# A change to a kernel

A Trainium2 kernel in raw Bass. Each change is traced through the code before it is run; then its result is given, and at the end why.

## The inputs

From the reference program:

~~~python
D_MODEL = 1024
BATCH = 1
SEQ = 256
DEPTH = 1
SC_WIDTH = D_MODEL // 4
SC_GROUPS = 4
SC_KERNEL = 3
SB_HEAD_DIM = 64
SB_HEADS = (D_MODEL // 4) // SB_HEAD_DIM
SB_WIDTH = SB_HEADS * SB_HEAD_DIM
SB_BLOCK = 128
SSM_INNER = D_MODEL // 2
SSM_HEAD_DIM = 64
SSM_HEADS = SSM_INNER // SSM_HEAD_DIM
SSM_GROUPS = 2
SSM_STATE = 64
SSM_CONV = 4
SSM_CHUNK = 256
SSM_CONV_DIM = SSM_INNER + 2 * SSM_GROUPS * SSM_STATE
N_BRANCH = 3
FFN_HIDDEN = -(-8 * D_MODEL // (3 * 256)) * 256
NORM_EPS = 1e-6
N_MOD = 6
PROJ_SIZES = (SC_WIDTH, SC_WIDTH, SC_WIDTH,
              SB_WIDTH, SB_WIDTH, SB_WIDTH,
              SSM_INNER, SSM_CONV_DIM, SSM_HEADS,
              D_MODEL, D_MODEL, D_MODEL)
IN_PROJ = sum(PROJ_SIZES)
MIX_WIDTH = D_MODEL
ATTN_WIDTH = MIX_WIDTH // 2
POOL_WIDTH = MIX_WIDTH - ATTN_WIDTH
N_HEADS = 8
HEAD_DIM = ATTN_WIDTH // N_HEADS
DILATED_BRANCHES = ((128, 1), (512, 4), (2048, 16))
MAX_SPAN = 2048
Q_BLOCK = 128
POOL_WINDOWS = (2, 4, 8, 16)
def setup_inputs(seed=0):
    out = dict(first_inputs(seed))
    for name, value in second_inputs(seed + 1).items():
        if name != "x":
            out[name + "_2"] = value
    return out
def setup_inputs(seed=0):
    import zlib
    import numpy as np
    out = dict(_drawn_inputs(seed))
    spreads = {}
    factors = {'ssm_conv_b': 8.0,
     'ssm_d': 6.394,
     'ssm_norm_w': 4.662,
     'b_ada_2': 5.412,
     'norm1_g_2': 5.341,
     'pool_scale_2': 3.599,
     'norm2_g_2': 3.697}
    for name, (base, spread) in spreads.items():
        noise = np.random.default_rng([zlib.crc32(name.encode()), seed]).standard_normal(out[name].shape)
        drawn = base * np.exp(spread * noise) if base else spread * noise
        out[name] = __import__('jax').numpy.asarray(drawn.astype(out[name].dtype))
    for name, factor in factors.items():
        out[name] = (out[name] * factor).astype(out[name].dtype)
    return out
~~~

## The kernel

This version passes the check below. Parts that the changes do not touch are left out, as marked.

~~~python
from collections import deque
from contextlib import ExitStack
import numpy as np
import concourse.bass as bass
from concourse import mybir
ALU = mybir.AluOpType
ACT = mybir.ActivationFunctionType
F32 = mybir.dt.float32
F32R = mybir.dt.float32r
U32 = mybir.dt.uint32
X = mybir.AxisListType.X
P = 128
D = 1024
T = 256
NT = T // P
KC = D // P
UNIT = 2048
RING = 3
FB = 22
PAIRS = FB // 2
# ... lines 21 to 31 left out
ORDER = [("xbc", j) for j in range(3)] + [("sc", j) for j in range(3)] + [("qk", 0), ("qk", 1), ("v", 0)]
ORDER += [("z", 0), ("z", 1)] + [("gl", j) for j in range(12)]
ORDER += [("br", j) for j in range(4)] + [("wo", j) for j in range(4)]
ORDER += [("gu", 0), ("gu", 1)]
for _i in range(1, PAIRS):
    ORDER += [("gu", 2 * _i), ("dn", _i - 1), ("gu", 2 * _i + 1)]
ORDER += [("dn", PAIRS - 1)]
ORDER += [("qk2", j) for j in range(4)] + [("u2", 0), ("u2", 1), ("v2", 0), ("v2", 1)]
ORDER += [("wo2", j) for j in (1, 3, 0, 2)] + [("wq", j) for j in range(8)]
AT = {name: n for n, name in enumerate(ORDER)}
UNITS = len(ORDER)
SPLIT0 = AT["gu", 0]
SPLITS = AT["wo2", 1] - SPLIT0
# ... lines 45 to 47 left out
MOD_FRONT = 28
MOD_READS = [8, 20, 24, 48]
def DONE(kind, j):
    return AT[kind, j] + 1
# ... lines 52 to 65 left out
for _name, _n in (("c", 8), ("c2", 8), ("mod_b", 96), ("g_pre_mix", 8), ("g_pre_ffn", 8), ("g_post_mix", 8),
                  ("g_post_ffn", 8), ("norm1", 8), ("norm2", 8), ("ssm_b", 6), ("ssm_w", 24), ("sc_w", 6),
                  ("ssm_norm", 4), ("pool_scale", 4), ("ssm_d", 4), ("dt_b", 8), ("a_log", 8),
                  ("ident", P), ("tri", P), ("ones", P), ("suffix", P), ("w_dt", 64),
# ... lines 70 to 75 left out
def build(nc, stream, mod_w, small, x, band, final_g, experts, out):
    with ExitStack() as ctx:
# ... lines 78 to 107 left out
        diag = sb("diag", D)
# ... lines 109 to 113 left out
        cols = sb("cols", 64)
        stat = sb("stat", 64)
        dtb = sb("dtb", 192)
        ps = ctx.enter_context(nc.psum_tensor("ps", [P, 8, 512], F32))
        BM, BX = 2, 7
# ... lines 119 to 125 left out
        def c_(name, a=0, b=None):
            lo, hi = SMALL[name]
            return sm[:, lo + a:(hi if b is None else lo + b)]
        slot = [cut(ring, s * UNIT, UNIT) for s in range(RING)]
        gates = cut(gate_area, 0, 24, T)
        scratch_at, held_at = SMALL["suffix"][0], SMALL["count"][1] - UNIT
        query_w = [cut(mod_ring, n * UNIT, UNIT) for n in range(2)] + [cut(gate_area, n * UNIT, UNIT) for n in range(3)]
        query_w += [sm[:, held_at:held_at + UNIT], cut(areaA, 6144, UNIT), cut(areaB, 6144, UNIT)]
        row = ([cut(areaB, r * UNIT, UNIT) for r in range(3)] + slot + [spare[:, :]]
               + [query_w[0], mT_flat[:, :]] + query_w[1:] + [hT_flat[:, :]])
        def mod_place(m):
            if 2 <= m < 5:
                return cut(gate_area, (m - 2) * UNIT, UNIT)
            if 5 <= m < MOD_EARLY:
                return cut(areaB, (m - 5) * UNIT, UNIT)
            return cut(mod_ring, (m % 2) * UNIT, UNIT)
        def early_bank(j):
            return (BM, BX, BM, BM)[j]
# ... lines 144 to 150 stand in the diff
            return mod_in[m % 2], 16 * ((m - MOD_EARLY) // 2 + 1)
        xbc_raw = cut(areaA, 0, 6, T + 3)
        xbc = cut(areaA, 1554, 6, T)
        sc = cut(areaA, 3090, 6, T)
        cx = cut(areaA, 4626, 2, T + 2)
        ya = cut(areaA, 5142, 2, T)
        qk = cut(areaA, 5654, 4, T)
        v1 = cut(areaA, 6678, NT, T)
        zg = cut(areaA, 7190, 4, T)
        sbl = cut(areaB, 0, 4, 384)
        sba = cut(areaB, 1536, 4, 384)
        decay = cut(areaB, 3072, 8, 384)
        a_rep = cut(areaB, 6144, 16, P)
        x_tok = cut(areaB, 8192, NT, 512)
        yb = cut(areaB, 9216, 2, T)
        yc = cut(areaB, 0, 4, T)
# ... lines 167 to 174 left out
        qk2 = cut(areaA, 0, 8, T)
# ... lines 176 to 183 left out
        diag2 = mod_sum[:, 4 * T:4 * T + D]
# ... lines 185 to 192 left out
        final_row = diag[:, :]
# ... lines 194 to 220 left out
        diag_ready, row_mm, row_ready = sem("diag_ready"), sem("row_mm"), sem("row_ready")
# ... lines 222 to 234 left out
        silu_done, hid_ready, hid_step = sem("silu_done"), sem("hid_ready"), sem("hid_step")
# ... lines 236 to 252 left out
        mod_in = [sem("mod_in0"), sem("mod_in1")]
        mod_early_in = [sem(f"mod_early_in{n}") for n in range(MOD_EARLY)]
        mod_summed, mod_used, mod_read = sem("mod_summed"), sem("mod_used"), sem("mod_read")
# ... lines 256 to 258 left out
        class Steps:
            def __init__(self, eng, s):
                self.eng, self.s, self.n = eng, s, 0
            def __call__(self, ins):
                ins.then_inc(self.s, 1)
# ... lines 264 to 268 left out
        def _(sp):
            n_c, n_late = SMALL["c2"][1], SMALL["pool_w"][0]
            sp.dma_start(sm[:, 0:n_c], small[:, 0:n_c]).then_inc(c_in, 16)
            def load_pair(j):
                for m in (2 * j, 2 * j + 1):
                    sp.dma_start(mod_place(m), mod_w[m]).then_inc(mod_arrived(m)[0], 16)
# ... lines 275 to 286 left out
            def load(i, s, split):
                if split:
                    sp.wait_ge(lo_dve, RING * i + (s - RING + 1 - SPLIT0))
                    sp.wait_ge(lo_pool, RING * i + (s - RING + 1 - SPLIT0))
                else:
                    sp.wait_ge(unit_done, RING * i + (s - RING + 1))
                sp.dma_start(slot[s], stream[bass.ds(RING * i + s, 1)].rearrange("o p n -> p (o n)"))\
                    .then_inc(w_in[s], 16)
            edge, edge2 = (SPLIT0 + RING) // RING, (SPLIT0 + SPLITS + RING) // RING
            with sp.Fori(1, edge) as i:
                for s in range(RING):
                    load(i, s, False)
            for s in range(RING):
                load(edge, s, RING * edge + s >= SPLIT0 + RING)
            with sp.Fori(edge + 1, edge2) as i:
                for s in range(RING):
                    load(i, s, True)
            assert RING * edge2 == SPLIT0 + SPLITS + RING
            def load_query(h):
                sp.dma_start(query_w[h], stream[AT["wq", h]]).then_inc(query_in[h], 16)
            sp.dma_start(spare[:, :], stream[AT["wo2", 2]]).then_inc(wo2_in, 16)
            sp.wait_ge(mod_summed, MODS)
# ... lines 309 to 325 left out
        def _(pe):
            mm = nc.tensor.matmul
            def arrived(kind, j):
                u = AT[kind, j]
# ... lines 330 to 337 left out
            def mod_sum_over_partitions(m, columns=None):
                for b in range(2):
                    if m < MOD_EARLY and not columns:
                        at = 8 * (m % 2) + 2 * (m // 2) + b
                        o = ps[:, early_bank(m // 2), at:at + 1]
                    else:
                        o = columns[b] if columns else ps[:, BM, 2 * m + b:2 * m + b + 1]
                    at = T * sum_place(m) + b * P
                    last = mm(o, mod_sum[:, at:at + P], c_("ones", 0, 1),
                              start=True, stop=True)
                last.then_inc(mod_used, 1)
            def mod_units(*ms):
                for m in ms:
                    pe.wait_ge(mod_summed, m + 1)
                    if m in MOD_READS:
                        pe.wait_ge(mod_read, MOD_EARLY // 2 + MOD_READS.index(m))
                    elif m in (4, 6):
                        pe.wait_ge(mod_read, (1, 3)[m // 2 - 2])
                    mod_sum_over_partitions(m)
            def gemm_T(w, bank, rhs, new=None):
                for b in range(2):
                    for k in range(KC):
# ... lines 360 to 362 left out
                        last = mm(ps[:, bank, b * T:(b + 1) * T], w[:, at:at + P], rhs[:, k, :],
                                  start=(k == 0), stop=(k == KC - 1))
                return last
            def parts(kind, j):
                u = AT[kind, j]
                pe.wait_ge(lo_dve, u - SPLIT0 + 1)
                pe.wait_ge(lo_pool, u - SPLIT0 + 1)
# ... lines 370 to 375 left out
            def gemm3_T(w, bank):
                for b in range(2):
                    for k in range(KC):
                        at = (b * KC + k) * P
                        last = mm3(ps[:, bank, b * T:(b + 1) * T], [v[:, at:at + P] for v in w],
# ... lines 381 to 388 left out
                return n % 2
            def proj_T(kind, j):
                w = arrived(kind, j)
                gemm_T(w, bank_free(), hT).then_inc(unit_done, 1)
            def transposes(n):
                for t in range(NT):
                    pe.wait_ge(xn_ready, NT * n + t + 1)
                    for k in range(KC):
                        last = nc.tensor.transpose(ps[:, B3 + k // 2, (k % 2) * T + t * P:(k % 2) * T + (t + 1) * P],
                                                   xn[:, t, k * P:(k + 1) * P], c_("ident"))
                        if t == NT - 1 and k % 2:
                            last.then_inc(x_T, 1)
            def hT_chunk(n, k):
                if n == 0:
                    pe.wait_ge(hT_act, k + 1)
                elif k >= 4:
# ... lines 405 to 415 stand in the diff
                    broadcast_half(n, h)
            def wide(kind, j, lhs):
                w = arrived(kind, j)
                bank = B3 + 2 * (j // 2)
                for t in range(NT):
                    for k in range(4):
                        kk = 4 * (j % 2) + k
                        last = mm(ps[:, bank + t, :], lhs[:, kk, t * P:(t + 1) * P], w[:, 512 * k:512 * k + 512],
                                  start=(kk == 0), stop=(kk == KC - 1))
                last.then_inc(unit_done, 1)
            pe.wait_ge(small_in, 16)
            mod_units(0, 1)
            transposes(0)
            def xbc_part(j, *ks):
                w = arrived("xbc", j)
                for b in range(2):
                    for k in ks:
                        pe.wait_ge(hT_act, k + 1)
                        at = (b * KC + k) * P
                        last = mm(ps[:, (0, 1, BX)[j], b * T:(b + 1) * T], w[:, at:at + P], hT[:, k, :],
# ... lines 436 to 439 left out
            mod_units(2, 3)
            xbc_part(0, 2, 3)
            mod_units(4, 5)
# ... lines 443 to 445 left out
            mod_units(6, 7)
# ... lines 447 to 454 left out
            for t in range(NT):
                for k in range(KC):
                    last = mm(ps[:, BX, 8 * t:8 * t + 8], hT[:, k, t * P:(t + 1) * P],
# ... lines 458 to 464 left out
            bank = bank_free()
            for t in range(NT):
                for k in range(KC):
                    last = mm(ps[:, bank, t * T:(t + 1) * T], hT[:, k, t * P:(t + 1) * P], w[:, k * T:(k + 1) * T],
# ... lines 469 to 483 left out
            for j in range(12):
                proj_T("gl", j)
                if j in (0, 3, 10):
                    mod_units(*range(8 + 4 * (0, 3, 10).index(j), 12 + 4 * (0, 3, 10).index(j)))
                if j == 2:
                    pe.wait_ge(sb_lk, 1)
                    for h in range(4):
                        sb_scores(h, 0, False)
                        mm(ps[:, B3 + h, P:T], c_("ones"), sbl[:, h, T:T + P], start=False, stop=False)
# ... lines 493 to 496 left out
                if j in (3, 4):
# ... lines 498 to 501 left out
                    for b in range(4):
                        last = nc.tensor.transpose(ps[:, BX, b * P:(b + 1) * P], xbc[:, b, t * P:(t + 1) * P],
                                                   c_("ident"))
                    last.then_inc(xs_T, 1)
                if j == 5:
                    pe.wait_ge(a_ready, 1)
                    pe.wait_ge(x_tok_ready, NT)
                    acs = ps[:, BX, 0:16]
                    mm(acs[:, 0:8], c_("tri"), dtb[:, 16:24], start=True, stop=True)
                    mm(acs[:, 8:16], c_("ones"), dtb[:, 16:24], start=True, stop=False)
                    mm(acs[:, 8:16], c_("tri"), dtb[:, 24:32], start=False, stop=True).then_inc(acs_col_mm, 1)
                if j == 6:
# ... lines 514 to 516 left out
                    for h in range(4):
                        r = slice(64 * (h % 2), 64 * (h % 2) + 64)
                        o = ps[r, BX, (h // 2) * T:(h // 2) * T + T]
# ... lines 520 to 548 left out
                if j == 9:
                    pe.wait_ge(ysq_ready, 1)
                    pe.wait_ge(sb_y, 1)
                    for g in range(2):
                        for b in range(2):
                            last = mm(ps[:, BX, g * T:(g + 1) * T], c_("ones"), ysq[:, 2 * g + b, :], start=(b == 0),
# ... lines 555 to 577 left out
            broadcast_half(0, 0)
            wide("wo", 1, mT)
            broadcast_half(0, 1)
# ... lines 581 to 599 left out
            mod_units(*range(20, 24))
            tile_transposes(1, 1)
            def gate_up(j, bank):
                gemm3_T(parts("gu", j), bank).then_inc(unit_done, 1)
# ... lines 604 to 614 left out
                        last.then_inc(y_tile, 1)
                last.then_inc(unit_done, 1)
            def first_two(kind, new):
                both = (parts(kind, 0), parts(kind, 1))
                for k in (0, 4, 1, 5, 2, 6, 3, 7):
                    hT_chunk(new, k)
                    for j, w in enumerate(both):
                        for b in range(2):
                            at = (b * KC + k) * P
                            last = mm3(ps[:, j, b * T:(b + 1) * T], [v[:, at:at + P] for v in w],
                                       [v[:, k, :] for v in hT_parts], k == 0 and b == 0, k == KC - 1,
                                       skip_group_check=True)
                        if k == KC - 1:
                            last.then_inc(unit_done, 1)
            first_two("gu", 1)
            pe.wait_ge(hid_ready, 1)
            gate_up(2, 0)
# ... lines 632 to 637 stand in the diff
                    u0 = AT["gu", 4] + n
                    pe.wait_ge(lo_dve, 3 * i + (u0 - SPLIT0 + 1 - 6))
                    pe.wait_ge(lo_pool, 3 * i + (u0 - SPLIT0 + 1 - 6))
                    return w_hi[u0 % RING], w_lo[u0 % RING]
                w = parts_of(0)
# ... lines 643 to 662 stand in the diff
                pe.wait_ge(evac, 23 + j - 1)
                gemm3_T(w, j % 2).then_inc(unit_done, 1)
            def token_part(kind, j, t, bank):
                w = parts(kind, j)
                for k in range(4):
                    kk = 4 * j + k
                    last = mm3(ps[:, bank, :], [v[:, kk, t * P:(t + 1) * P] for v in hT_parts],
                               [v[:, 512 * k:512 * k + 512] for v in w], kk == 0, kk == KC - 1)
                return last
            def att_scores(b):
                pe.wait_ge(evac, 27)
                if b:
                    pe.wait_ge(at_read, b)
                for n in range(4):
                    h = 4 * b + n
                    r = slice(64 * (h % 2), 64 * (h % 2) + 64)
                    q, k = qk2[r, h // 2, :], qk2[r, 4 + h // 2, :]
# ... lines 680 to 695 left out
            def att_values(b):
# ... lines 697 to 701 left out
                for n in range(4):
                    h = 4 * b + n
                    r = slice(64 * (h % 2), 64 * (h % 2) + 64)
                    o = ps[r, BX, (n // 2) * T:(n // 2) * T + T]
# ... lines 706 to 715 left out
            broadcast_half(2, 0)
            att_scores(1)
            broadcast_half(2, 1)
            pe.wait_ge(mod_read, MOD_EARLY // 2 + 3)
            token_part("v2", 0, 0, BM)
# ... lines 721 to 728 left out
            pe.wait_ge(row_ready, 6)
            token_part("v2", 0, 1, BX).then_inc(unit_done, 1)
# ... lines 731 to 736 left out
            token_part("v2", 1, 0, BM)
            token_part("v2", 1, 1, BX).then_inc(unit_done, 1)
# ... lines 739 to 778 left out
            def first_scores(t):
                for p in range(2):
                    last = mm(ps[:, BM, (2 * t + p) * P:(2 * t + p + 1) * P],
# ... lines 782 to 789 left out
            broadcast_half(3, 0)
            wo2_part(2, 1).then_inc(unit_done, 1)
            broadcast_half(3, 1)
            broadcast_half(4, 0)
            broadcast_half(4, 1)
# ... lines 795 to 799 left out
            def sub_scores(h):
                pe.wait_ge(evac, 31 + h + 1)
                if h in (1, 3):
                    pe.wait_ge(row_ready, 10 if h == 1 else 12)
                if h >= 2:
                    pe.wait_ge(s_ready, h - 1)
                for t in range(NT):
                    for p in range(2):
                        last = mm(ps[:, (BM, BX)[h % 2], (2 * t + p) * P:(2 * t + p + 1) * P],
# ... lines 809 to 829 left out
            for h in range(1, HEADS):
# ... lines 831 to 834 left out
                if h == 3:
                    pe.wait_ge(s_ready, 2)
                    broadcast_half(5, 0)
                    expert_sums(n, n + 3)
                    broadcast_half(5, 1)
# ... lines 840 to 846 left out
        def _(act):
# ... lines 848 to 874 left out
            def hT_part(n):
                for k in range(KC if n == 0 else 4):
                    act.wait_ge(x_T, KC // 2 * n + (k // 2 + 1 if n == 0 else 2 * (k // 4) + 2))
                    src = transposed(n, k)
                    act.wait_ge(col_ready, 2 * (k // 2) + 2 if n == 0 else (8, 10, 11, 15)[n])
                    scale, bias = (cols[:, c + k:c + k + 1] for c in (16 * n, 16 * n + 8))
                    A(by_tile(hT[:, k, :]), src, ACT.Identity, scale=scale, bias=bias).then_inc(hT_act, 1)
                    if n in (1, 2):
                        A(by_tile(hT_h[:, k, :]), src, ACT.Identity, scale=scale, bias=bias).then_inc(hTh_act, 1)
            def hT_tile(t):
                act.wait_ge(col_ready, 15)
                for k in range(KC):
                    act.wait_ge(x_T, KC // 2 * (3 + t) + 2 * (k // 4) + 2)
                    A(hT[:, k, t * P:(t + 1) * P], ps[:, B3 + t + 2 * (k // 4), (k % 4) * P:(k % 4 + 1) * P],
                      ACT.Identity, scale=cols[:, 48 + k:49 + k], bias=cols[:, 56 + k:57 + k]).then_inc(hT_act, 1)
            def copy_out(kind, j, dst, func=ACT.Identity, scale=1.0, bank=0, w=512):
                act.wait_ge(unit_done, DONE(kind, j))
                src = ps[:, bank, :].rearrange("p (b t) -> p b t", b=2)
                A(dst, src, func, scale=scale).then_inc(evac, 1)
            def split_hi(u, i=0):
                act.wait_ge(w_in[u % RING], i * 16 + 16 * (u // RING + 1))
# ... lines 896 to 904 stand in the diff
            gate_halves = [gate_row[:, 0:512], gate_row[:, 512:1024]]
            act.wait_ge(c_in, 16)
            A(cols[:, 48:64], c_("c", 0, 16), ACT.Silu).then_inc(c_silu, 1)
            act.wait_ge(x_in, 16)
            squares(0, [x_sb[:, t, :] for t in range(NT)], [xn[:, t, :] for t in range(NT)])
            square_root(0, 2)
            act.wait_ge(small_in, 16)
            A(dtb[:, 32:40], c_("a_log"), ACT.Exp).then_inc(a_exp, 1)
            hT_part(0)
            n = 0
            for j in range(3):
                copy_out("xbc", j, xbc_raw[:, 2 * j:2 * j + 2, 3:], bank=(0, 1, BX)[j])
                n += 1
            for j in range(3):
                copy_out("sc", j, sc[:, 2 * j:2 * j + 2, :], bank=n % 2)
                n += 1
# ... lines 921 to 924 left out
            for j in range(2):
                copy_out("qk", j, qk[:, 2 * j:2 * j + 2, :], scale=(0.125 if j == 0 else 1.0), bank=n % 2)
                n += 1
            copy_out("v", 0, v1, bank=n % 2)
# ... lines 929 to 939 left out
            for j in range(2):
                copy_out("z", j, zg[:, 2 * j:2 * j + 2, :], func=ACT.Silu, bank=n % 2)
                n += 1
            for j in range(12):
                copy_out("gl", j, gates[:, 2 * j:2 * j + 2, :], func=ACT.Sigmoid, bank=n % 2)
                n += 1
                if j in (3, 4):
                    act.wait_ge(xs_T, j - 2)
                    A(x_tok[:, j - 3, :], ps[:, BX, :], ACT.Identity).then_inc(x_tok_ready, 1)
# ... lines 949 to 951 left out
                if j == 6:
                    act.wait_ge(sb_out, 1)
                    A(yb, ps[:, BX, :].rearrange("p (b t) -> p b t", b=2), ACT.Identity).then_inc(sb_y, 1)
# ... lines 955 to 962 left out
            row_copy(0, gate_halves)
            act.wait_ge(merged, 4)
            split_hi(SPLIT0)
            A(stat[:, 46:47], c_("ones", 0, 1), ACT.Sqrt)
# ... lines 967 to 978 left out
            x_square_root(1, 1)
            split_hi(SPLIT0 + 1)
            hT_part(1)
            split_hi(SPLIT0 + 2)
            for f in range(2):
                act.wait_ge(unit_done, DONE("gu", f))
                A(sg[:, f, :], ps[:, f, 0:T], ACT.Silu).then_inc(silu_done, 1)
                split_hi(SPLIT0 + 3 + f)
            with act.Fori(1, PAIRS) as i:
                for f in range(2):
                    act.wait_ge(unit_done, 3 * i + (AT["gu", 2 + f] - 3 + 1))
                    act.wait_ge(hid_ready, 2 * i + (f - 1))
                    A(sg[:, f, :], ps[:, f, 0:T], ACT.Silu).then_inc(silu_done, 1)
                    if f == 0:
                        split_hi(SPLIT0 + 5 - 3, i)
                        split_hi(SPLIT0 + 6 - 3, i)
# ... lines 995 to 1001 stand in the diff
                y_square(2, 0, b)
            y_square_root(2, 0)
            act.wait_ge(unit_done, DONE("dn", PAIRS - 1))
            for b in range(2):
                y_square(2, 1, b)
            y_square_root(2, 1)
            x_squares(2, 0)
            x_squares(2, 1)
            x_square_root(2, 0)
            x_square_root(2, 1)
            split_hi(AT["qk2", 2])
            hT_part(2)
            for j in range(4):
                copy_out("qk2", j, qk2[:, 2 * j:2 * j + 2, :], bank=j % 2)
                split_hi(AT["qk2", 3] + j)
            split_hi(AT["v2", 1])
            def token_major(kind, dst, banks):
                act.wait_ge(unit_done, DONE(kind, 1))
                for t in range(NT):
                    A(dst[:, t, :], ps[:, banks[t], :], ACT.Identity).then_inc(evac, 1)
# ... lines 1022 to 1027 left out
            def pT_copy(b):
# ... lines 1029 to 1032 left out
                A(pT, flat_ps[:, at:at + 1536].rearrange("p (a b) -> p a b", a=4), ACT.Identity).then_inc(at_pT, 1)
            def o_copy(b):
                act.wait_ge(at_pv, b + 1)
                A(mT[:, 2 * b:2 * b + 2, :], ps[:, BX, :].rearrange("p (b t) -> p b t", b=2), ACT.Identity)\
# ... lines 1037 to 1041 left out
            row_copy(2, gate_halves)
            att_exp(1)
            act.wait_ge(pool_mm, 1)
            A(pooled, flat_ps[:, 0:1024].rearrange("p (a b) -> p a b", a=4), ACT.Identity).then_inc(pool_ev, 1)
            pT_copy(0)
            act.wait_ge(pool_out, 1)
            for g in range(4):
                A(pool_T[:, g, :], flat_ps[:, g * T:(g + 1) * T], ACT.Identity,
                  scale=c_("pool_scale", g, g + 1)).then_inc(act_step if g < 3 else pool_y, 1)
            step.n += 3
            token_major("v2", v2, (BM, BX))
# ... lines 1053 to 1055 left out
            A(stat[:, 46:47], c_("ones", 0, 1), ACT.Sqrt)
# ... lines 1057 to 1064 left out
            A(cut(qh[:, 0, :], 0, 2, T)[:, :, 0:P], cut(ps[:, 0, :], 0, 2, T)[:, :, 0:P], ACT.Identity)\
                .then_inc(q_first, 1)
            act.wait_ge(s_first_mm, 1)
            A(score[0][:, 0:T], ps[:, BM, 0:T], ACT.Identity).then_inc(s_first, 1)
            row_copy(3, scale_row)
            row_copy(4, shift_row)
            def score_copy(h):
# ... lines 1072 to 1074 left out
                A(score[h], ps[:, (BM, BX)[h % 2], :], ACT.Identity).then_inc(s_ready, 1)
            def head_copy(h):
# ... lines 1077 to 1079 left out
                A(qh[:, h % 2, :], ps[:, h % 2, :], ACT.Identity).then_inc(evac, 1)
# ... lines 1081 to 1084 left out
            def weigh(n):
# ... lines 1086 to 1092 left out
                step(A(weight, weight, ACT.Identity, scale=gate_h[h % 2][:, t, n % TOPK:n % TOPK + 1]))
# ... lines 1094 to 1096 left out
                A(spread_w[n // FEW % 2][:, n % FEW, :], c_("ident"), ACT.Identity, scale=weight)\
# ... lines 1098 to 1103 left out
            A(cut(qh[:, 0, :], 0, 2, T)[:, :, P:T], cut(ps[:, 0, :], 0, 2, T)[:, :, P:T], ACT.Identity).then_inc(evac, 1)
            act.wait_ge(s_mm, 1)
            A(score[0][:, T:2 * T], ps[:, BM, T:2 * T], ACT.Identity).then_inc(s_ready, 1)
            for n in range(EXPERTS_EACH):
                if n:
                    weigh(n)
                for h in range(1, HEADS):
                    first = ROWS_BEFORE_QUERY[h]
                    if n == first + 2:
                        head_copy(h)
                        if h == 3:
                            half_copy(5, 0, gate_halves[0])
                    if h == 3 and n == first + 5:
                        half_copy(5, 1, gate_halves[1])
# ... lines 1118 to 1128 left out
            A(stat[:, 46:47], c_("ones", 0, 1), ACT.Sqrt)
# ... lines 1130 to 1136 left out
            A(xn[:, 1, 512:], y_tmp[:, 0:512], ACT.Identity, scale=stat[:, 45:46]).then_inc(last_out, 1)
# ... lines 1138 to 1140 left out
        def _(pool):
            def load_mods(m0, m1):
                with pool.Fori(m0 // 2, m1 // 2) as i:
                    for n in range(2):
                        pool.wait_ge(mod_summed, 2 * i + (n - 1))
                        pool.sem_inc(pool_go, 1)
                        pool.dma_start(cut(mod_ring, n * UNIT, UNIT),
                                       mod_w[bass.ds(2 * i + n, 1)].rearrange("o p n -> p (o n)"))\
                            .then_inc(mod_in[n], 16)
            load_mods(MOD_EARLY, MOD_FRONT + 2)
            def load_mod(m, i=0):
                pool.wait_ge(mod_summed, i * 2 + (m - 1))
                pool.sem_inc(pool_go, 1)
                pool.dma_start(cut(mod_ring, (m % 2) * UNIT, UNIT),
                               mod_w[bass.ds(i * 2 + m, 1)].rearrange("o p n -> p (o n)")).then_inc(mod_in[m % 2], 16)
            def split_lo(u, i=0):
                s = u % RING
                pool.wait_ge(hi_ready, i * RING + (u - SPLIT0 + 1))
                nc.gpsimd.tensor_tensor(w_lo[s][:, HALF:], slot[s][:, HALF:], w_hi[s][:, HALF:].bitcast(F32),
                                        ALU.subtract).then_inc(lo_pool, 1)
            def hT_split(n):
                for m, k in enumerate(range(4)):
                    pool.wait_ge(hTh_act, 4 * (n - 1) + m + 1)
                    nc.gpsimd.tensor_tensor(hT_l[:, k, :], hT[:, k, :], hT_h[:, k, :].bitcast(F32),
                                            ALU.subtract).then_inc(hT_lo, 1)
            split_lo(SPLIT0)
            split_lo(SPLIT0 + 1)
            hT_split(1)
# ... lines 1169 to 1182 stand in the diff
                split_lo(u)
            pool.wait_ge(rows_open, 1)
            for n in range(EXPERTS_EACH):
                if n % TOPK == 0:
                    pool.wait_ge(idx_ready, n // TOPK + 1 if n == 0 else n // TOPK + 2)
                if n == 8:
                    pool.wait_ge(idx_ready, 2)
                if n == NT * TOPK:
                    pool.wait_ge(row_mm, 12)
                    pool.dma_start(final_row[:, :], final_g).then_inc(final_in, 16)
                if n == 3:
                    pool.wait_ge(unit_done, DONE("wo2", 3))
                if n == 5:
                    pool.wait_ge(unit_done, DONE("wo2", 0))
                if n == 6:
                    pool.wait_ge(unit_done, DONE("wo2", 2))
# ... lines 1199 to 1204 left out
                pool.indirect_dma_start(row[ROW_OF[n]], None, experts,
                                        bass.IndirectOffsetOnAxis(ap=idx[:, n:n + 1], axis=0))\
                    .then_inc(row_in[ROW_OF[n]], 16)
        @block.vector
        def _(dve):
# ... lines 1210 to 1231 left out
            def gate_y(n, t, b):
                half = slice(512 * b, 512 * b + 512)
                dve.wait_ge(y_sq, 4 * (n - 1) + (2 * t + b if n == 2 else 2 * b + t) + 1)
                V.tensor_tensor(xn[:, t, half], ps[:, B3 + 2 * b + t, :], gate_row[:, half], ALU.mult).then_inc(gated, 1)
            def add_y(n, t):
# ... lines 1237 to 1241 left out
                for b in range(2):
                    half = slice(512 * b, 512 * b + 512)
                    V.scalar_tensor_tensor(out=x_sb[:, t, half], in0=xn[:, t, half], scalar=r, in1=x_sb[:, t, half],
# ... lines 1245 to 1269 left out
            def hT_part(n):
                dve.wait_ge(col_ready, (8, 10, 11, 15)[n])
                for k in range(4, KC):
                    dve.wait_ge(x_T, KC // 2 * n + (k // 2 + 1 if n == 0 else 2 * (k // 4) + 2))
                    src = transposed(n, k)
                    scale, bias = (cols[:, c + k:c + k + 1] for c in (16 * n, 16 * n + 8))
                    ins = V.tensor_scalar(by_tile(hT[:, k, :]), src, scale, bias, ALU.mult, ALU.add)
                    if n in (1, 2):
                        step(ins)
                        step(V.tensor_scalar(by_tile(hT_h[:, k, :]), src, scale, bias, ALU.mult, ALU.add))
                        step.wait()
                        ins = V.tensor_tensor(hT_l[:, k, :], hT[:, k, :], hT_h[:, k, :].bitcast(F32), ALU.subtract)
                    ins.then_inc(hT_dve, 1)
            def mod_products(places, first, vec, wait_for):
                o = [mod_sum[:, n * T:(n + 1) * T] for n in (first, first + 1)]
                for k in range(KC):
                    for n in range(2):
                        w = places[n].rearrange("p (k c) -> p k c", k=KC)[:, k, :]
                        if k == 0:
                            ins = V.tensor_scalar(o[n], w, vec[:, k:k + 1], None, ALU.mult)
                        else:
                            wait_for(1 if k < KC - 1 or n == 0 else 0)
                            ins = V.scalar_tensor_tensor(out=o[n], in0=w, scalar=vec[:, k:k + 1], in1=o[n],
                                                         op0=ALU.mult, op1=ALU.add)
                        if k < KC - 1:
                            yield ins
                        else:
                            ins.then_inc(mod_summed, 1)
            def split_lo(u, i=0):
                s = u % RING
                dve.wait_ge(hi_ready, i * RING + (u - SPLIT0 + 1))
                V.tensor_tensor(w_lo[s][:, 0:HALF], slot[s][:, 0:HALF], w_hi[s][:, 0:HALF].bitcast(F32),
                                ALU.subtract).then_inc(lo_dve, 1)
            def mod_units(m0, m1, between=None):
                for m in range(m0, m1, 2):
                    if m == 0:
                        dve.wait_ge(c_silu, 1)
                    elif m >= 4:
                        dve.wait_ge(mod_used, m - 2 if m < MOD_EARLY else max(MOD_EARLY, m - 6))
                    for n in range(2):
                        dve.wait_ge(*mod_arrived(m + n))
                    vec = cols[:, 48 + 8 * (m // 24):56 + 8 * (m // 24)]
                    for at, ins in enumerate(mod_products([mod_place(m), mod_place(m + 1)], sum_place(m), vec,
                                                          step.wait)):
                        step(ins)
                        if at == 3 and between:
                            between()
            def early_columns(j):
                dve.wait_ge(small_in, 16)
                dve.wait_ge(mod_used, 2 * j + 2)
# ... lines 1320 to 1323 left out
                V.scalar_tensor_tensor(out=cols[:, 2 * j:2 * j + 2], in0=modT[:, 8 + 2 * j:10 + 2 * j], scalar=1.0,
                                       in1=c_("g_pre_mix", 2 * j, 2 * j + 2), op0=ALU.add, op1=ALU.mult)\
                    .then_inc(col_ready, 1)
                V.tensor_copy(cols[:, 8 + 2 * j:10 + 2 * j], modT[:, 2 * j:2 * j + 2]).then_inc(col_ready, 1)
            def modulation(m0, m1):
                dve.wait_ge(mod_used, m1)
                V.tensor_tensor(modT[:, 2 * m0:2 * m1], ps[:, BM, 2 * m0:2 * m1], c_("mod_b", 2 * m0, 2 * m1),
# ... lines 1331 to 1333 left out
            diag3 = diag[:, :].rearrange("p (k n) -> p k n", k=8)
            def spread(n, vec):
# ... lines 1336 to 1339 left out
                V.tensor_tensor(diag2.rearrange("p (k n) -> p k n", k=8) if n == 4 else diag3, ident8,
# ... lines 1341 to 1343 left out
            mod_units(0, 2)
            normalise_input()
            mod_units(2, 4, lambda: early_columns(0))
            mod_units(4, 6, lambda: early_columns(1))
            early_columns(2)
            mod_units(6, 8)
            early_columns(3)
            for k in range(4):
                for b in range(6):
# ... lines 1353 to 1357 left out
                    else:
                        step.wait(5)
                        ins = V.scalar_tensor_tensor(out=xbc[:, b, :], in0=xbc_raw[:, b, k:k + T], scalar=w,
                                                     in1=xbc[:, b, :], op0=ALU.mult, op1=ALU.add)
                        if k < 3:
                            step(ins)
                        else:
                            ins.then_inc(conv_done, 1)
# ... lines 1366 to 1370 left out
            step(V.tensor_tensor(lin.rearrange("p (t h) -> p t h", t=NT),
                                 ps[:, BX, 0:16].rearrange("p (t h) -> p t h", t=NT),
# ... lines 1373 to 1377 left out
            mod_units(8, 10)
# ... lines 1379 to 1414 left out
            mod_units(10, 12)
# ... lines 1416 to 1424 left out
            mod_units(12, 18)
# ... lines 1426 to 1428 left out
            mod_units(18, 20)
            dve.wait_ge(acs_col_mm, 1)
            V.tensor_copy(dtb[:, 176:192], ps[:, BX, 0:16]).then_inc(acs_read, 1)
            mod_units(20, 22)
# ... lines 1433 to 1449 left out
            mod_units(22, 24)
# ... lines 1451 to 1460 left out
            V.tensor_scalar(ysq[:, 0:2, :], ps[:, BX, :].rearrange("p (b t) -> p b t", b=2), 1.0 / (2 * P), EPS, ALU.mult,
# ... lines 1462 to 1465 left out
            for b in range(4):
                ins = V.scalar_tensor_tensor(out=yc[:, b, :], in0=yc[:, b, :], scalar=c_("ssm_norm", b, b + 1),
                                             in1=ysq[:, b // 2, :], op0=ALU.mult, op1=ALU.mult)
                if b < 3:
                    step(ins)
            step.wait()
            ins.then_inc(yc_ready, 1)
# ... lines 1473 to 1476 left out
            step(V.scalar_tensor_tensor(out=cols[:, 16:24], in0=modT[:, 32:40], scalar=1.0, in1=c_("g_pre_ffn"),
                                        op0=ALU.add, op1=ALU.mult))
            V.tensor_copy(cols[:, 24:32], modT[:, 24:32]).then_inc(col_ready, 2)
            mod_units(24, 26)
# ... lines 1481 to 1491 left out
                step.wait()
                V.tensor_tensor(mT[:, 2 * j:2 * j + 2, :], pr[0], pr[2], ALU.add).then_inc(merged, 1)
            mod_units(26, MOD_FRONT)
            split_lo(SPLIT0)
            dve.wait_ge(row_ready, 2)
            gate_y(1, 0, 0)
            gate_y(1, 1, 0)
            residual_and_norm(1)
            split_lo(SPLIT0 + 1)
            hT_part(1)
            def hidden(f, i=0):
                dve.wait_ge(silu_done, i * 2 + (f + 1))
                up = ps[:, f, T:2 * T]
                V.tensor_tensor(hid[:, f, :], sg[:, f, :], up, ALU.mult).then_inc(hid_step, 1)
                V.tensor_tensor(hid_h[:, f, :], sg[:, f, :], up, ALU.mult).then_inc(hid_step, 1)
                dve.wait_ge(hid_step, i * 4 + (2 * f + 2))
# ... lines 1508 to 1513 stand in the diff
            step(V.tensor_tensor(modT[:, 40:48], modT[:, 40:48], c_("g_post_ffn"), ALU.mult))
            step.wait()
# ... lines 1516 to 1536 stand in the diff
            step.wait()
            V.tensor_copy(cols[:, 40:48], modT[:, 48:56]).then_inc(col_ready, 1)
            dve.wait_ge(row_ready, 4)
            gate_y(2, 0, 0)
            residual_and_norm(2)
            hT_part(2)
            spread(2, modT[:, 64:72])
            for u in range(AT["qk2", 2], AT["v2", 1]):
                split_lo(u)
            V.scalar_tensor_tensor(out=modT[:, 80:88], in0=modT[:, 80:88], scalar=1.0, in1=c_("norm2"),
                                   op0=ALU.add, op1=ALU.mult).then_inc(col_ready, 2)
            dve.wait_ge(col_ready, 13)
            V.tensor_copy(cols[:, 48:56], modT[:, 80:88]).then_inc(col_ready, 1)
            V.tensor_copy(cols[:, 56:64], modT[:, 72:80]).then_inc(col_ready, 1)
            def att_logits(b):
                dve.wait_ge(at_s, b + 1)
                if b:
                    dve.wait_ge(at_exp, 8)
                for n in range(4):
                    slope = 2.0 ** (-(4 * b + n + 1))
                    ins = V.scalar_tensor_tensor(out=pexp[:, n, :], in0=c_("dist"), scalar=-8.0 * slope,
                                                 in1=ps[:, B3 + n, 0:384], op0=ALU.mult, op1=ALU.add)
                    if n < 3:
                        step(ins)
                ins.then_inc(at_read, 1)
# ... lines 1562 to 1567 left out
            def att_weights(b):
# ... lines 1569 to 1577 left out
                for t, (lo, hi) in enumerate(((0, P), (P, 384))):
                    ins = V.tensor_tensor(p[:, :, lo:hi], p[:, :, lo:hi],
                                          stat[:, 16 + 4 * t:20 + 4 * t].unsqueeze(2).to_broadcast([P, 4, hi - lo]),
                                          ALU.mult)
                    if t == 0:
                        step(ins)
                step.wait()
                ins.then_inc(at_p, 1)
            att_logits(0)
            split_lo(AT["v2", 1])
# ... lines 1588 to 1594 left out
            def last_attention_residual(t):
                if t == 0:
                    dve.wait_ge(row_ready, 6)
# ... lines 1598 to 1617 left out
            def own(ins):
                ins.then_inc(route_step, 1)
# ... lines 1620 to 1743 left out
            def with_rows(t, n, rows, op):
                dve.wait_ge(row_ready, 2 * n + 2)
                dve.wait_ge(x_T, KC // 2 * (4 + t))
                for b in range(2):
                    half = xn[:, t, 512 * b:512 * b + 512]
                    step(V.tensor_tensor(half, half, rows[b], op))
# ... lines 1750 to 1754 left out
            def last_residual(t, b):
                half = slice(512 * b, 512 * b + 512)
                step(V.tensor_tensor(y_tmp[:, half], ps[:, B3 + 2 * t + b, :], gate_row[:, half], ALU.mult))
                step.wait()
                ins = V.tensor_tensor(x_sb[:, t, half], x_sb[:, t, half], y_tmp[:, half], ALU.add)
                if t == 1 or b == 1:
                    ins.then_inc(res_done, 1)
                else:
                    step(ins)
# ... lines 1764 to 1782 left out
            for n in range(8, EXPERTS_EACH):
# ... lines 1784 to 1789 left out
                if n == EXPERTS_EACH - 12:
                    dve.wait_ge(row_ready, 12)
# ... lines 1792 to 1843 left out
def _constants():
# ... lines 1845 to 1858 left out
    return {
        "ident": p == c, "tri": p <= c, "ones": np.ones((P, P)), "suffix": p >= c,
# ... lines 1861 to 1864 left out
def kernel(**inputs):
# ... lines 1866 to 1877 left out
    hidden = FB * P
    gu = f["w_ffn_in"].reshape(KC, P, 2, FB, P).transpose(3, 1, 2, 0, 4).reshape(FB, P, UNIT)
    w2 = f["w_in_2"]
    kinds = {
# ... lines 1882 to 1886 left out
        "wo": _m_units(f["w_o"]), "gu": gu,
        "dn": f["w_ffn_out"].reshape(PAIRS, 2, P, D).transpose(0, 2, 1, 3).reshape(PAIRS, P, UNIT),
        "qk2": _t_units(w2[:, 0:1024]), "v2": _m_units(w2[:, 1024:1536]), "u2": _m_units(w2[:, 1536:2048]),
        "wo2": _m_units(f["w_out_2"]), "wq": _t_units(f["peer_wq_2"]),
    }
    assert hidden == f["w_ffn_out"].shape[0]
# ... lines 1893 to 1927 left out
~~~

## The check

Each version is built for the chip and then run in the instruction-level simulator with its race detector on. The run must end, and the outputs must be finite and agree with the reference within bounds. A version can fail by a data race, a semaphore race, a deadlock, NaN or inf, wrong values, a read of memory that it has not written, or a refusal by the build. The simulator fills memory that was never written with NaN and refuses most reads of bytes that still belong to an earlier tile.

## Change 1, to the kernel above

~~~diff
--- before.py
+++ after.py
@@ -144,7 +144,7 @@
         def sum_place(m):
             if m < MOD_EARLY:
                 return m % 4
-            return m % 8 if m < MOD_FRONT else m % 2
+            return m % 8 if m < MOD_FRONT + 2 else m % 2
         def mod_arrived(m):
             if m < MOD_EARLY:
                 return mod_early_in[m], 16
@@ -405,11 +405,11 @@
                     pe.wait_ge(hT_dve, 4 * (n - 1) + k - 3)
                 else:
                     pe.wait_ge(hT_lo, 4 * (n - 1) + k + 1)
-            def broadcast_half(n, h):
+            def broadcast_half(n, h, bank=BX):
                 pe.wait_ge(diag_ready, n + 1)
-                if 2 * n + h > 0:
+                if bank == BX and 2 * n + h > 0:
                     pe.wait_ge(row_ready, 2 * n + h)
-                mm(ps[:, BX, :], c_("ones"), (diag2 if n == 4 else diag)[:, 512 * h:512 * h + 512], start=True, stop=True)\
+                mm(ps[:, bank, :], c_("ones"), (diag2 if n == 4 else diag)[:, 512 * h:512 * h + 512], start=True, stop=True)\
                     .then_inc(row_mm, 1)
             def broadcast_row(n):
                 for h in range(2):
@@ -632,6 +632,7 @@
             mod_units(*range(24, MOD_FRONT))
             pe.wait_ge(hid_ready, 2)
             down(parts("dn", 0), True, False)
+            mod_units(MOD_FRONT, MOD_FRONT + 1)
             gate_up(3, 1)
             with pe.Fori(2, PAIRS) as i:
                 def parts_of(n):
@@ -643,20 +644,21 @@
                 pe.wait_ge(hid_ready, 2 * i - 1)
                 gemm3_T(w, 0).then_inc(unit_done, 1)
                 for n in range(2):
-                    pe.wait_ge(mod_summed, 2 * i + (25 + n))
-                    mod_sum_over_partitions(n, [ps[:, BM, bass.ds(4 * i + (48 + 2 * n + b), 1)] for b in range(2)])
+                    pe.wait_ge(mod_summed, 2 * i + (27 + n))
+                    mod_sum_over_partitions(n, [ps[:, BM, bass.ds(4 * i + (52 + 2 * n + b), 1)] for b in range(2)])
                 w = parts_of(1)
                 pe.wait_ge(hid_ready, 2 * i)
                 down(w, False, False)
                 gemm3_T(parts_of(2), 1).then_inc(unit_done, 1)
             broadcast_half(1, 0)
-            mod_units(46, 47)
-            broadcast_half(1, 1)
+            pe.wait_ge(hid_ready, FB - 1)
+            broadcast_half(1, 1, 0)
             pe.wait_ge(hid_ready, FB)
             down(parts("dn", PAIRS - 1), False, True)
             tile_transposes(2, 0)
             tile_transposes(2, 1)
             evacs[0] = 24
+            pe.wait_ge(row_ready, 4)
             first_two("qk2", 2)
             for j in range(2, 4):
                 w = parts("qk2", j)
@@ -896,9 +898,9 @@
                 if u >= SPLIT0 + RING:
                     act.wait_ge(unit_done, i * RING + (u - RING + 1))
                 A(w_hi[u % RING], slot[u % RING], ACT.Identity).then_inc(hi_ready, 1)
-            def half_copy(n, h, half):
+            def half_copy(n, h, half, bank=BX):
                 act.wait_ge(row_mm, 2 * n + h + 1)
-                A(half, ps[:, BX, :], ACT.Identity).then_inc(row_ready, 1)
+                A(half, ps[:, bank, :], ACT.Identity).then_inc(row_ready, 1)
             def row_copy(n, halves):
                 for h in range(2):
                     half_copy(n, h, halves[h])
@@ -995,7 +997,8 @@
                     else:
                         split_hi(SPLIT0 + 7 - 3, i)
             act.wait_ge(gated, 4)
-            row_copy(1, gate_halves)
+            half_copy(1, 0, gate_halves[0])
+            half_copy(1, 1, gate_halves[1], 0)
             A(stat[:, 46:47], c_("ones", 0, 1), ACT.Sqrt)
             act.wait_ge(y_tile, 2)
             for b in range(2):
@@ -1169,14 +1172,16 @@
             split_lo(SPLIT0 + 2)
             split_lo(SPLIT0 + 3)
             split_lo(SPLIT0 + 4)
-            with pool.Fori(1, PAIRS - 1) as i:
+            load_mod(MOD_FRONT + 2)
+            load_mod(MOD_FRONT + 3)
+            with pool.Fori(1, PAIRS - 2) as i:
                 split_lo(SPLIT0 + 5 - 3, i)
-                load_mod(28, i)
-                load_mod(29, i)
+                load_mod(30, i)
+                load_mod(31, i)
                 split_lo(SPLIT0 + 6 - 3, i)
                 split_lo(SPLIT0 + 7 - 3, i)
             pool.dma_start(cut(areaA, 4096, 2048), band).then_inc(band_in, 16)
-            for u in range(AT["dn", PAIRS - 1], AT["qk2", 2]):
+            for u in range(AT["gu", 2 * PAIRS - 2], AT["qk2", 2]):
                 split_lo(u)
             hT_split(2)
             for u in range(AT["qk2", 2], SPLIT0 + SPLITS):
@@ -1508,6 +1513,7 @@
                 V.tensor_tensor(hid_l[:, f, :], hid[:, f, :], hid_h[:, f, :].bitcast(F32), ALU.subtract)\
                     .then_inc(hid_ready, 1)
             split_lo(SPLIT0 + 2)
+            mod_units(MOD_FRONT, MOD_FRONT + 2)
             hidden(0)
             hidden(1)
             modulation(20, 24)
@@ -1516,21 +1522,26 @@
             spread(1, modT[:, 40:48])
             split_lo(SPLIT0 + 3)
             split_lo(SPLIT0 + 4)
-            with dve.Fori(1, PAIRS) as i:
+            def ffn_splits_and_hidden(i, products):
                 split_lo(SPLIT0 + 5 - 3, i)
                 dve.wait_ge(unit_done, 3 * i + (AT["dn", 0] - 3 + 1))
                 hidden(0, i)
-                dve.wait_ge(mod_used, 2 * i + 26)
+                products(i)
+                hidden(1, i)
+                split_lo(SPLIT0 + 6 - 3, i)
+                split_lo(SPLIT0 + 7 - 3, i)
+            def second_mods(i):
+                dve.wait_ge(mod_used, 2 * i + 28)
                 for n in range(2):
-                    dve.wait_ge(mod_in[n], 16 * i + (mod_arrived(26)[1]))
+                    dve.wait_ge(mod_in[n], 16 * i + (mod_arrived(28)[1]))
                 own = [0]
-                for ins in mod_products([mod_place(26), mod_place(27)], sum_place(MOD_FRONT), cols[:, 56:64],
+                for ins in mod_products([mod_place(28), mod_place(29)], sum_place(MOD_FRONT + 2), cols[:, 56:64],
                                         lambda n: dve.wait_ge(mod_step, 14 * i + (own[0] - n - 14))):
                     ins.then_inc(mod_step, 1)
                     own[0] += 1
-                hidden(1, i)
-                split_lo(SPLIT0 + 6 - 3, i)
-                split_lo(SPLIT0 + 7 - 3, i)
+            with dve.Fori(1, PAIRS - 1) as i:
+                ffn_splits_and_hidden(i, second_mods)
+            ffn_splits_and_hidden(PAIRS - 1, lambda i: None)
             modulation(24, 48)
             step(V.scalar_tensor_tensor(out=cols[:, 32:40], in0=modT[:, 56:64], scalar=1.0, in1=c_("norm1"),
                                         op0=ALU.add, op1=ALU.mult))
~~~

### Trace

**Step 1. The hunks.**
- `sum_place`: units 28 and 29 move from `mod_sum` places 0, 1 to 4, 5.
- `broadcast_half`: gains `bank`, and waits `row_ready` only for BX.
- PE: `mod_units(28, 29)` is added after `dn 0`. The loop's sums shift by two units (`27 + n`, columns `52 + ...`). `mod_units(46, 47)` goes. `broadcast_half(1, 1)` moves to bank 0 behind `hid_ready` 21, and a `row_ready` 4 wait precedes `first_two("qk2", 2)`.
- ACT: `half_copy` gains `bank`; row 1's second half reads bank 0.
- Pool: units 30, 31 load before the loop. The loop runs 1..8, `band` is issued one trip earlier, and the static splits start at `gu 20`.
- DVE: `mod_units(28, 30)` comes before `hidden(0)`. The loop runs 1..9 with units 28+2i, and trip 10 is unrolled without products.

**Step 2. Do loads, products and sums still name the same unit?**
Pool's front `load_mods(8, 30)` covers 8..29. The static loads add 30 and 31. Loop trip i loads 30+2i and 31+2i: trip 1 gives 32, 33; trip 5 gives 40, 41; trip 8 gives 46, 47. All 48 are covered once.
DVE sums 28, 29 statically, then 28+2i: trip 1 is 30, 31 and trip 9 is 46, 47.
PE trip 2 waits `mod_summed` 31 and 32 and writes columns from 4·2+52 = 60 = 2·30. Trip 10 waits 47 and 48 and writes 92..95, so the columns end exactly at 96.

**Step 3. DMA arrival counts.**
`mod_arrived(28)` is `mod_in[0]`, 16·(20//2+1) = 176. In the loop the wait is 16i+176: trip 1 gives 192, which is unit 30's (22//2+1 = 12). Trip 9 gives 320, and unit 46 is the 20th load on its semaphore. Only one load per slot is in flight, because load 30 waits `mod_summed` 29 (unit 28 consumed) and load 32 waits 2+29 = 31 (unit 30 consumed). No partial increments of two DMAs can mix.

**Step 4. Are `mod_sum` places overwritten too early?**
Units 28, 29 take places 28%8 = 4 and 5, last held by units 20, 21. DVE `mod_units(28, 30)` waits `mod_used` max(8, 22) = 22, so both have been read.
PE's `mod_sum_over_partitions` uses the same `sum_place`, hence reads 4 and 5 for units 28 and 29. `diag2` covers places 4..7, but its printed use is row 4, much later. Any other alias lies in left-out lines.
Units 30, 31: `sum_place(30)` is 30%2 = 0, and PE's loop passes m = n = 0, 1, giving `n % 4` = 0, 1. Places 0, 1 last held 24, 25; trip 1 waits `mod_used` 30. Trip 2 waits 32, which PE trip 2 raises by reading 30, 31. Trip 9 waits 46, raised by PE trip 9. The two sides agree.
The scalar column for m = 28 is `cols[:, 56:64]`, the same as in the loop; `hT_part(1)` reads columns 16..31 and does not disturb it.

**Step 5. Can the new waits form a cycle near the start?**
Pool's `load_mod(30)` waits for `mod_summed` 29. DVE reaches that after `split_lo(SPLIT0 + 2)` and `hT_part(1)`, which depend on Pool work already issued. It needs loads 28, 29, which went out before Pool's `split_lo(SPLIT0)`.
PE reaches `mod_units(28, 29)` after `dn 0`; `mod_summed` 30 was posted before `hidden(0)`, so PE does not stall on later DVE work.
DVE trip 1 waits `unit_done` for `dn 0`, then `mod_used` 30, which PE raises before `gu 3`. Neither depends on DVE's own trip-1 products.

**Step 6. A middle trip and the last.**
Pool trip 7 splits unit SPLIT0+23, then waits `mod_summed` 43 for load 44. DVE trip 7 makes 42, 43 after `hidden(0, 7)`, which needs `dn 6` (unit 21). That needs `lo_pool` through 22, given in Pool trip 6. DVE trip 7 also needs `mod_used` 42, from PE trip 7, which sums units 40, 41 before `dn 6`. The chain always points to an earlier trip.
PE trip 10 waits `mod_summed` 48 from DVE trip 9. DVE's unrolled trip 10 has no products and needs only `dn 9` and the silu results. `modulation(24, 48)` waits `mod_used` 48, now raised in PE trip 10.

**Step 7. Split coverage on Pool.**
Trip 8 ends at SPLIT0+4+24 = SPLIT0+28. `AT["gu", 20]` is SPLIT0+29, as gu20, dn9, gu21 and dn10 are 29..32. Nothing is skipped or repeated, and the slot index u%RING keeps its cycle.
DVE trip 10 makes 32, 33, 34 as its formula did before.

**Step 8. Is the earlier `band` DMA a hazard?**
It writes areaA 4096..6143. The printed views there (`sc`, `cx`, `ya`, `qk`) belong to the first block, finished before the FFN, and Pool's `hi_ready` waits place it after that. FFN buffers live in every trip, the last included; no printed view there is used only in trips 9 and 10. The definitions at lines 167 to 183 are left out, so this rests on the printed views.

**Step 9. Bank 0 for row 1's second half: who still reads it?**
The last FFN writer of bank 0 is `gu 20`. ACT reads its first half for `sg`, DVE its second half twice. `hid_ready` 21 is raised by the `hid_l` subtract of `hidden(0, 10)`, after `silu_done` 21 and after `hid_step` shows both bank reads done. PE waits exactly `FB - 1` = 21 before the matmul, so neither PSUM nor bank collision arises. PE writes from `gu 21` go to bank 1.
The matmul has `start=True`, so its 512 columns overwrite the old data.

**Step 10. Does the copy keep its order and the next writer wait?**
`row_mm` reaches 3 after half 0 and 4 after half 1. ACT waits 3 for BX and 4 for bank 0, since `2 * n + h + 1` is unchanged. ACT's preceding `gated` 4 is unchanged.
After bank 0 the next writer is `first_two("qk2", 2)`, j = 0. The added `pe.wait_ge(row_ready, 4)` closes it: ACT attaches that increment to the copy itself, a completion signal as the Trainium skill's PSUM page requires. `down` uses the B3 banks and `tile_transposes` also targets the rows from B3, as far as printed; row 2's `broadcast_half` waits `row_ready` 4 on BX.
Could that wait deadlock? ACT reaches `half_copy(1, 1)` after its loop, whose last split needs `gu 21` done. PE has issued that, and `hid_ready` 21 does not need the broadcast. The path is open.

**Step 11. Bank BM readers.**
`modulation(20, 24)` reads BM; PE's unit 24 waits `mod_read` 6 for it, and units 28, 29 follow on PE. The next BM reader, `modulation(24, 48)`, follows all sums through `mod_used` 48. The unit 28 call needs no `MOD_READS` wait. No simultaneous access remains.

**Step 12. Weighing.**
No printed line breaks. The counts agree on first, middle and last trips. The riskiest new access is the broadcast into bank 0, closed by `pe.wait_ge(hid_ready, FB - 1)` before it and `pe.wait_ge(row_ready, 4)` after it. Residual doubt is with unseen aliases of `mod_sum` places 4, 5 and areaA. The forecast is a pass.

Verdict before the run: it passes the check (chance of passing: 88 in 100).

### Result

The version passed the check. It also gave the right result on a Trainium2 chip.

## Why change 1 passed

A near version failed with a data race:

~~~text
PsumBankConflict: PSUM bank conflict (core 0): PE WRITE(ps) and the earlier Activation READ(ps) both use PSUM bank 0, partitions 0-31, and nothing orders them: the earlier instruction is Activation instruction #130 and engine PE is only synchronized with Activation instructions through #129.
Prior Instruction I-3167 : ACT Activation wait:S[hid_ready]>=R[Activation_tmp_3164] out=[dt.float32@areaA_set:[[8216, 128], [1, 256]]] in=[dt.float32@ps_set:[[4096, 128], [1, 256]], 0, 1, 0] func=ActivationFunctionType.Silu  update:S[silu_done]++1
[cut]
~~~

From that version to this one:

~~~diff
--- before.py
+++ after.py
@@ -652,4 +652,5 @@
                 gemm3_T(parts_of(2), 1).then_inc(unit_done, 1)
             broadcast_half(1, 0)
+            pe.wait_ge(hid_ready, FB - 1)
             broadcast_half(1, 1, 0)
             pe.wait_ge(hid_ready, FB)
~~~

The riskiest spot is `broadcast_half(1, 1, 0)`. Its matmul overwrites bank 0, which `gu 20` filled and ACT's Silu and DVE's two multiplies still read.

`pe.wait_ge(hid_ready, FB - 1)` holds it back: 21 is reached only by the `hid_l` subtract of `hidden(0, 10)`. That follows `silu_done` 21 (ACT's read finished) and the `hid_step` wait for both DVE multiplies. Afterwards `pe.wait_ge(row_ready, 4)` keeps `first_two("qk2", 2)` off bank 0 until ACT has copied the row.

The near version lacks only the first wait. The last `hid_ready` value PE had waited for there was 20, in loop trip 10, which belongs to `hidden(1, 9)`. The message fits: "PE WRITE(ps) and the earlier Activation READ(ps) both use PSUM bank 0", the read being a Silu, with PE synchronized one Activation instruction short (through #129, not #130). The PE instruction is not named in the visible text, but the added wait can order only the broadcast, since `pe.wait_ge(hid_ready, FB)` already stands before every later PE instruction.

The rule is the PSUM page's: TensorE and ScalarE must not touch one bank and quadrant at once; the message reports the same conflict as unordered.

The shifted mod counts also agree: loads cover 8 to 47, sums end at `mod_summed` 48, columns at 95.

The trace in hindsight. The forecast was right. Step 9 decided it, naming the wait that the near version lacks; step 10 closed the following write. Two slips, both in step 6. The first: "The chain always points to an earlier trip". DVE trip 7 waits on PE trip 7 twice, for `dn 6` and for `mod_used` 42; the cycle is broken because PE trip 7 needs DVE only through trip 6 (`hid_ready` 14, `mod_summed` 42, `lo_dve` 23) and Pool only through trip 6 (`lo_pool` 23). The second: DVE's unrolled trip 10 does not need "only `dn 9` and the silu results"; its three `split_lo` calls also wait `hi_ready` 33 to 35 from ACT's trip 10, whose splits need units only through `gu 21`, so no cycle arises. The conclusion stands. The other counts recount correctly. Step 8 (areaA aliases, FFN buffers), the doubt over `mod_sum` places 4 and 5, and the banks of `down` and `tile_transposes` in step 10 rested on left-out lines. The pass settles them for the checker, and the chip gave the right result.

To carry over. When a broadcast or other matmul is moved to a PSUM bank that earlier work used, find the last reader of that bank on each engine and check that a wait on the writing engine covers that reader, directly or through an increment that follows it, then check the next writer against the new reader.
